# A change to a kernel

A Trainium2 kernel in raw Bass. Each change is traced through the code before it is run; then its result is given, and at the end why.

## The inputs

From the reference program:

~~~python
D_MODEL = 1024
BATCH = 1
SEQ = 512
DEPTH = 2
N_EVEN = (DEPTH + 1) // 2
N_ODD = DEPTH // 2
DN_ALPHA = (2 * DEPTH) ** 0.25
DN_BETA = (8 * DEPTH) ** -0.25
LN_EPS = 1e-5
RWKV_WIDTH = D_MODEL // 2
RWKV_HEAD_DIM = 64
RWKV_HEADS = RWKV_WIDTH // RWKV_HEAD_DIM
W_LORA = 64
A_LORA = 64
G_LORA = 128
RWKV_GN_EPS = 64e-5
RWKV_COLS = 3 * RWKV_WIDTH + W_LORA + A_LORA + G_LORA
RWKV_SPLITS = [RWKV_WIDTH, 2 * RWKV_WIDTH, 3 * RWKV_WIDTH, 3 * RWKV_WIDTH + W_LORA, 3 * RWKV_WIDTH + W_LORA + A_LORA]
LRU_WIDTH = D_MODEL // 2
LRU_BLOCKS = 8
LRU_BLOCK = LRU_WIDTH // LRU_BLOCKS
LRU_C = 8.0
LRU_CONV = 4
EVEN_IN = RWKV_COLS + 2 * LRU_WIDTH
EVEN_MIX = RWKV_WIDTH + LRU_WIDTH
CONF_WIDTH = D_MODEL // 2
CONF_CONV = 31
SSM_INNER = D_MODEL
SSM_HEAD_DIM = 64
SSM_HEADS = SSM_INNER // SSM_HEAD_DIM
SSM_GROUPS = 2
SSM_HEADS_PER_GROUP = SSM_HEADS // SSM_GROUPS
SSM_STATE = 128
SSM_CONV = 4
SSM_CHUNK = 128
SSM_XBC = SSM_INNER + 2 * SSM_GROUPS * SSM_STATE
N_MEM = 256
~~~

The reference program's inputs, by name, type and shape:

~~~text
x: float32 [1, 512, 1024]
mem: float32 [1, 256, 1024]
ev_w_in: float32 [1, 1024, 2816]
ev_mu: float32 [1, 1792]
ev_w0: float32 [1, 512]
ev_w2: float32 [1, 64, 512]
ev_a0: float32 [1, 512]
ev_a2: float32 [1, 64, 512]
ev_g2: float32 [1, 128, 512]
ev_k_k: float32 [1, 512]
ev_k_a: float32 [1, 512]
ev_r_k: float32 [1, 8, 64]
ev_gn_g: float32 [1, 512]
ev_gn_b: float32 [1, 512]
ev_lru_conv_w: float32 [1, 4, 512]
ev_lru_conv_b: float32 [1, 512]
ev_lru_wa: float32 [1, 8, 64, 64]
ev_lru_ba: float32 [1, 512]
ev_lru_wx: float32 [1, 8, 64, 64]
ev_lru_bx: float32 [1, 512]
ev_lru_lam: float32 [1, 512]
ev_w_out: float32 [1, 1024, 1024]
od_w_in: float32 [1, 1024, 3600]
od_cf_conv_w: float32 [1, 31, 512]
od_cf_conv_b: float32 [1, 512]
od_cf_ln_g: float32 [1, 512]
od_cf_ln_b: float32 [1, 512]
od_ssm_conv_w: float32 [1, 4, 1536]
od_ssm_conv_b: float32 [1, 1536]
od_dt_bias: float32 [1, 16]
od_a_log: float32 [1, 16]
od_d_skip: float32 [1, 16]
od_ssm_norm_g: float32 [1, 1024]
od_w_out: float32 [1, 1536, 1024]
xa_wq: float32 [2, 1024, 1024]
xa_wk: float32 [2, 1024, 1024]
xa_wv: float32 [2, 1024, 1024]
xa_wo: float32 [2, 1024, 1024]
ffn_w1: float32 [2, 1024, 4096]
ffn_w2: float32 [2, 4096, 1024]
ln_mix_g: float32 [2, 1024]
ln_mix_b: float32 [2, 1024]
ln_mem_g: float32 [2, 1024]
ln_mem_b: float32 [2, 1024]
ln_ffn_g: float32 [2, 1024]
ln_ffn_b: float32 [2, 1024]
~~~

## The kernel

This version passes the check below. Parts that the changes do not touch are left out, as marked.

~~~python
from collections import deque
from contextlib import ExitStack
import concourse.bass as bass
from concourse import mybir
F32 = mybir.dt.float32
F32R = mybir.dt.float32r
ALU = mybir.AluOpType
ACT = mybir.ActivationFunctionType
AX_X = mybir.AxisListType.X
P = 128
T = 512
D = 1024
KD = D // P
NT = T // P
MEM = 256
HALF = 512
CHUNK = 1024
W_SLOTS = 3
PAD = 4
PW = PAD + T
ALPHA = 4.0 ** 0.25
# ... lines 22 to 25 left out
QUARTERS = 4
# ... lines 27 to 32 left out
POOL_TAPS = 14
# ... lines 34 to 42 left out
for _l in range(2):
# ... lines 44 to 48 left out
FIRST = {}
_n = 0
for _name, _count in STREAM:
    FIRST[_name] = _n
# ... lines 53 to 60 left out
VEC = {}
# ... lines 62 to 66 left out
TILES = []
for _l in range(2):
    if _l == 0:
# ... lines 70 to 72 left out
        for _v in range(1, 6):
            TILES += [(f"ryt0_{_v}", 1), (f"ryt1_{_v}", 1)]
            TILES += [(f"rz0_{_v}", 2 if _v < 5 else 1), (f"rz1_{_v}", 2 if _v < 5 else 1)]
        TILES += [("rgt0", 2), ("rtw0", 2), ("rgt1", 2), ("rtw1", 2), ("rg", 4), ("rat0", 2), ("rrho0", 2), ("rat1", 2),
                  ("rrho1", 2)]
        TILES += [("rst", 4), ("ro", 4)]
        TILES += [("out0", 4), ("rback", 4), ("out0", 4)]
    else:
# ... lines 81 to 83 left out
                    24: [("sbt", 2), ("scb", 2)], 25: [("free cacc", 3), ("sst", 2), ("cmean", 1)],
                    26: [("sst", 2), ("yoff", 2)], 27: [("sst", 2), ("csum", 1)], 28: [("yoff", 2), ("crb", 1), ("sbc0", 2)]}
        for _i in range(29):
            TILES += INSERTED.get(_i, []) + [(PLACE1[_i][0], 1)]
        TILES += [("yoff", 2)]
        for _h in range(8):
# ... lines 90 to 97 stand in the diff
    if _l == 0:
        TILES += [("lnt0_2", 8)]
BANK = {}
AFTER = {}
TILE_OWNER = []
_made = {}
_free = deque(range(8))
_last = [None] * 8
for _name, _count in TILES:
# ... lines 107 to 118 left out
TILES = [_tile for _tile in TILES if _tile[0] != "free cacc"]
# ... lines 120 to 138 left out
def build(nc, x_tok, x_feat, mem_feat, weights, vectors, lora, lru_w, ln_rows, out):
    with ExitStack() as ctx:
# ... lines 141 to 156 left out
        act_hi = sb("act_hi", [P, 12, T], F32R)
        act_lo = sb("act_lo", [P, 12, T], F32R)
        aux_at = place["at"]
        aux_hi = sb("aux_hi", [P, 8, T], F32R)
        aux_lo = sb("aux_lo", [P, 8, T], F32R)
        k_hi = sb("k_hi", [P, 8, MEM], F32R)
        k_lo = sb("k_lo", [P, 8, MEM], F32R)
        v_hi = sb("v_hi", [P, 2, D], F32R)
        v_lo = sb("v_lo", [P, 2, D], F32R)
        stage = sb("stage", [P, 8, T])
# ... lines 167 to 186 left out
        small = sb("small", [P, 256])
# ... lines 188 to 201 left out
        ALPHA_ = [pair("alpha0", after_p0, 0), pair("alpha1", after_p0, 1)]
# ... lines 203 to 205 left out
        NBT = [pair("nbt0", h_at, 0), pair("nbt1", h_at, 1)]
# ... lines 207 to 272 left out
        def S(name):
            if name not in sems:
                sems[name] = ctx.enter_context(nc.semaphore(name))
            return sems[name]
# ... lines 277 to 279 left out
        def bank(stg, i):
            return ps[BANK[stg, i]]
        def of(stg, suffix, n):
            return S(FAMILY[stg] + suffix), BEFORE[stg] + n
        def made(kind, n):
            return S("mixer_mm"), MADE[kind][n - 1]
        def out_sem(stg, n):
            return of(stg, "_out", RELEASED.get((stg, n), n))
# ... lines 288 to 294 left out
        def _(sp):
            sp.dma_start(stage[:, 0:2], x_feat[:, 0:2]).then_inc(S("x_in0"), 16)
            sp.dma_start(w_raw[:, 0], weights[0]).then_inc(landed[0], 16)
            for i in range(1, 4):
                sp.dma_start(stage[:, 2 * i:2 * i + 2], x_feat[:, 2 * i:2 * i + 2]).then_inc(S(f"x_in{i}"), 16)
            sp.dma_start(w_raw[:, 1], weights[1]).then_inc(landed[1], 16)
            sp.dma_start(vec[:], vectors).then_inc(S("vec_in"), 16)
            sp.dma_start(lora_sb[:], lora).then_inc(S("const_in"), 16)
            sp.dma_start(lru_sb[:], lru_w).then_inc(S("const_in"), 16)
            ln_at = {FIRST["out0"] + 6: 0, FIRST["up0_0"] + 2: 1, FIRST["down0_3"] + 1: 2,
                     FIRST["out1"] + 9: 3, FIRST["up1_0"] + 2: 4, FIRST["down1_3"] + 1: 5}
            for c in range(2, N_CHUNKS):
                if c >= W_SLOTS:
                    sp.wait_ge(S("w_split"), c - W_SLOTS + 1)
                sp.dma_start(w_raw[:, c % W_SLOTS], weights[SOURCE[c]]).then_inc(landed[c % W_SLOTS], 16)
                if c == FIRST["out0"] + 2:
                    sp.wait_ge(S("rst_mm"), 1)
                    sp.dma_start(h[:], x_tok).then_inc(S("h_in"), 16)
                if c in ln_at:
                    n = ln_at[c]
                    if n == 0:
                        sp.wait_ge(S("mix_done"), 1)
                    if n:
                        sp.wait_ge(S("h_ready"), NT * n)
                    sp.dma_start(gb[:], ln_rows[n:n + 1].to_broadcast([P, 2, D])).then_inc(S("gb_in"), 16)
                if c == FIRST["in1"] + 8:
                    sp.wait_ge(S("h_ready"), NT * 3)
                    sp.dma_start(spill, h[:]).then_inc(S("h_out"), 16)
                if c == FIRST["out1"] + 2:
# ... lines 324 to 334 stand in the diff
            sp.wait_ge(S("stored"), 16 * NT)
        @block.gpsimd
        def _(pool):
            def fill(t, value):
                pool.memset(t, value).then_inc(S("pool_step"), 1)
                fill.n += 1
# ... lines 341 to 390 left out
            pool.memset(small[:, 250:251], GN_EPS).then_inc(S("masks"), 1)
# ... lines 392 to 427 left out
            pool.wait_ge(S("mix_done"), 1)
# ... lines 429 to 455 left out
        def _(pe):
            def take(stg, i):
                if AFTER[stg, i]:
                    pe.wait_ge(*out_sem(*AFTER[stg, i]))
                return bank(stg, i)
            def mm3(o, whi, wlo, xhi, xlo, first, last):
                pe.matmul(o, whi, xlo, start=first, stop=False)
                pe.matmul(o, wlo, xhi, start=False, stop=False)
                return pe.matmul(o, whi, xhi, start=False, stop=last)
            def feature_major(stg, count, xhi, xlo, n, ready=None, between={}, place=None):
                banks = {}
                def piece(i, k):
                    c = FIRST[stg] + i
                    s = c % W_SLOTS
                    if k == 0:
                        banks[i] = take(*place[i]) if place else take(stg, i)
                        pe.wait_ge(S("w_split"), c + 1)
                    cols = slice(k * P, k * P + P)
                    last = mm3(banks[i][:, 0:n], w_hi[:, s, cols], w_lo[:, s, cols], xhi[:, k, 0:n], xlo[:, k, 0:n],
                               k == 0, k == KD - 1)
                    if k == KD - 1:
                        last.then_inc(S("chunk_done"), 1)
                first = 0
                if ready:
                    for k in range(KD + 1):
                        if k < KD:
                            pe.wait_ge(*ready(k))
                            piece(0, k)
                        if k:
                            piece(1, k - 1)
                    first = 2
                for i in range(first, count):
                    if i in between:
                        between[i]()
                    for k in range(KD):
                        piece(i, k)
            def token_major(stg, tiles, kts, xhi, xlo, ready=None, between=None, by_token=False, slot=range(12)):
                n_half = kts // 2
                for half in range(2):
                    o = [take(stg, half * tiles + t) for t in range(tiles)]
                    c0 = FIRST[stg] + half * n_half
                    def product(k, t):
                        s, kk = (c0 + k // 2) % W_SLOTS, k % 2
                        cols = slice(kk * HALF, kk * HALF + HALF)
                        tok = slice(t * P, t * P + P)
                        return mm3(o[t][:, 0:HALF], xhi[:, slot[k], tok], xlo[:, slot[k], tok], w_hi[:, s, cols],
                                   w_lo[:, s, cols], k == 0, k == kts - 1)
                    together = 2 if by_token and half else 1
                    for i in range(n_half - together):
                        pe.wait_ge(S("w_split"), c0 + i + 1)
                        for k in (2 * i, 2 * i + 1):
                            if between and half == 0 and k in between:
                                between[k]()
                            if ready and half == 0:
                                pe.wait_ge(*ready(k))
                            for t in range(tiles):
                                last = product(k, t)
                        last.then_inc(S("chunk_done"), 1)
                    pe.wait_ge(S("w_split"), c0 + n_half)
                    for t in range(tiles):
                        for k in range(kts - 2 * together, kts):
                            if ready and half == 0 and t == 0:
                                pe.wait_ge(*ready(k))
                            last = product(k, t)
                            if t == tiles - 1 and k % 2:
                                last.then_inc(S("chunk_done"), 1)
                        if t < tiles - 1:
                            last.then_inc(S("tokens_mm"), 1)
# ... lines 524 to 530 left out
            def low_rank(b):
# ... lines 532 to 537 left out
                for name, rows in (("rdec", slice(0, 64)), ("ra", slice(64, 128))):
                    for j in range(2):
                        o = take(f"{name}{b}", j)
                        col = slice((2 * b + j) * P, (2 * b + j) * P + P)
# ... lines 542 to 556 left out
            def within_chunks(b):
# ... lines 558 to 579 left out
                pe.wait_ge(*out_sem(f"rtok{b}", 8))
# ... lines 581 to 590 left out
            def level_y(b, v):
                n = 1 << v
                o = take(f"ryt{b}_{v}", 0)
                pe.wait_ge(*(out_sem(f"rz{b}_{v - 1}", 2) if v > 1 else (S("r_x0"), 2 * b + 2)))
# ... lines 595 to 599 left out
            def level_z(b, v):
                n = 1 << v
                x_, y_ = NBH[b], yt_(b, v)
                pe.wait_ge(*out_sem(f"ryt{b}_{v}", 1))
# ... lines 604 to 616 left out
            def transitions(b, part):
                if part:
                    pe.wait_ge(*out_sem(f"rgt{b}", 2))
# ... lines 620 to 637 left out
                for j in range(2):
                    o = take(f"rtw{b}", j)
                    if part == 0:
                        pe.wait_ge(*out_sem(f"rw{b}", j + 1))
# ... lines 642 to 644 left out
            def scan():
# ... lines 646 to 703 left out
                for b in range(2):
                    pe.wait_ge(*out_sem(f"rtw{b}", 2))
# ... lines 706 to 708 left out
                for b in range(2):
                    pe.wait_ge(*out_sem(f"rat{b}", 2))
                    pe.wait_ge(*out_sem(f"rrho{b}", 2))
# ... lines 712 to 720 left out
            def even_back():
                pe.wait_ge(S("ro_out"), 2 * NT)
# ... lines 723 to 734 left out
            def even_mixer():
                def project(n):
                    feature_major(IN0[n][0], IN0[n][1], act_hi, act_lo, T,
                                  ready=(lambda k: (S("x_split"), k // 2 + 1)) if n == 0 else None)
# ... lines 739 to 760 left out
                for b in range(2):
                    pe.wait_ge(*out_sem(f"rz{b}_5", 1))
# ... lines 763 to 801 left out
            def dt_last():
                o = take("slast", 0)
                pe.wait_ge(*out_sem("stok", 2))
# ... lines 805 to 831 left out
            def chunk_states(c):
                pe.wait_ge(*out_sem("sbt", c // 2 + 1))
# ... lines 834 to 838 left out
            def from_states(c):
                for g in range(2):
                    pe.wait_ge(*out_sem("sst", 2 * c - 2 + g + 1))
# ... lines 842 to 890 left out
            def to_features(l, which):
                n = 3 * l + which
                for t in range(NT):
                    if t < NT - 1:
                        pe.wait_ge(S("ln_rows"), (NT - 1) * n + t + 1)
                    else:
                        pe.wait_ge(S("ln_last"), n + 1)
                    for k in range(KD):
                        o = take(f"lnt{l}_{which}", k) if t == 0 else bank(f"lnt{l}_{which}", k)
                        last = pe.transpose(o[:, t * P:t * P + P], h[:, t, k * P:k * P + P], ident[:])
                        if t == NT - 1:
                            last.then_inc(S("lnt_mm"), 1)
            def attention(l):
                pe.wait_ge(S("mem_split"), l + 1)
                memv = [a[:].rearrange("p a t -> p (a t)")[:, 0:8 * MEM].rearrange("p (a t) -> p a t", a=8)
                        for a in (aux_hi, aux_lo)]
# ... lines 907 to 917 stand in the diff
                            hd = 2 * hp + q
                            for k in range(2):
                                last = mm3(o[:, q * MEM:q * MEM + MEM], aux_hi[:, 2 * hd + k, tok],
# ... lines 921 to 929 stand in the diff
                            for m in range(2):
                                n = 2 * q + m
# ... lines 932 to 949 stand in the diff
                                  ready=(lambda k: of(f"lnt{l}_1", "_out", k + 1)) if q == 0 else None)
                    token_major(f"down{l}_{q}", NT, KD, aux_hi, aux_lo,
                                ready=lambda k, q=q: of(f"up{l}_{q}", "_lo", k + 1), by_token=q == QUARTERS - 1)
            for l in range(2):
                if l == 0:
                    even_mixer()
                else:
                    feature_major("in1", 29, act_hi, act_lo, T, ready=lambda k: of("lnt0_2", "_out", k + 1),
                                  between={13: dt_tokens, 18: dt_last, 20: lambda: values_to_tokens(0),
# ... lines 959 to 962 left out
                token_major(f"out{l}", NT, 8 if l == 0 else 12, act_hi, act_lo,
                            ready=lambda k, l=l: (S("mix_lo"), 8 * l + k + 1),
                            between={2: lambda: square_sums(1), 4: lambda: square_roots(1)} if l else {3: even_back},
# ... lines 966 to 972 left out
        def _(act):
            n_split = [0]
            n_step = [0]
            def step(ins):
                n_step[0] += 1
                ins.then_inc(S("act_step"), 1)
                act.wait_ge(S("act_step"), n_step[0])
            counts = {"in_out": 14}
            def done(ins, name):
                counts[name] = counts.get(name, 0) + 1
                ins.then_inc(S(name), 1)
                act.wait_ge(S(name), counts[name])
            def split(upto):
                while n_split[0] < min(upto, N_CHUNKS):
                    c = n_split[0]
                    s = c % W_SLOTS
                    act.wait_ge(landed[s], 16 * (c // W_SLOTS + 1))
                    if c >= W_SLOTS:
                        act.wait_ge(S("chunk_done"), c - W_SLOTS + 1)
                    act.activation(w_hi[:, s], w_raw[:, s], ACT.Copy).then_inc(S("w_hi_done"), 1)
                    n_split[0] += 1
            def chunk(stg, i):
                c = FIRST[stg] + i
                split(c + W_SLOTS)
                act.wait_ge(S("chunk_done"), c + 1)
# ... lines 998 to 1037 left out
            for i in range(22):
# ... lines 1039 to 1041 left out
                if i < 14:
                    done(act.activation(p0[:, tile, PAD:PW], bank(stg, n)[:], ACT.Identity, bias=0.0,
                                        scale=omu[:, tile:tile + 1]), "r_in")
# ... lines 1045 to 1073 left out
            def tokens(b):
                k_, v_ = (p0[:, 4 * m + 2 * b:4 * m + 2 * b + 2, PAD:PW] for m in (1, 2))
                act.wait_ge(S("rbon_out"), 2 * b + 2)
                for n in range(8):
                    act.wait_ge(*made("rtok", 8 * b + n + 1))
                    dst = (ALPHA_[b], NBT[b], k_, v_)[n // 2]
# ... lines 1080 to 1149 left out
            split(FIRST["out0"] + 1 + W_SLOTS)
            for jj in range(4):
                act.wait_ge(S("r_mix"), jj + 1)
                done(act.activation(act_hi[:, 4 + jj], p0[:, jj, PAD:PW], ACT.Copy), "mix_hi")
            def ln_std(n):
                step(act.activation(small[:, 252:253], small[:, 251:252], ACT.Sqrt))
# ... lines 1156 to 1162 stand in the diff
                        done(act.activation(h[:, t], h[:, t], ACT.Identity, bias=lnmv[:, t, 1:2],
                                            scale=lnsd[:, t:t + 1]), "ln_rows")
                    if n % 3 == 0 and t == NT - 2:
                        split(FIRST[f"k{n // 3}"] + 1 + W_SLOTS)
            def feature_hi(l, which, k):
                stg = f"lnt{l}_{which}"
                c = 8 * (3 * l + which) + k
                act.wait_ge(*of(stg, "_mm", k + 1))
                done(act.activation(act_hi[:, k], bank(stg, k)[:], ACT.Identity, bias=V("lnb", c), scale=V("lng", c)),
                     "lnt_hi")
                if k % 2:
                    if k > 1:
# ... lines 1175 to 1180 stand in the diff
                done(act.activation(memv, stage[:].rearrange("p a t -> p (a t)")[:, 0:8 * MEM], ACT.Copy), "mem_hi")
            def attention(l):
                ln_std(3 * l)
                split(FIRST[f"k{l}"] + W_SLOTS)
                for i in range(8):
                    chunk(f"k{l}", i)
                    copy_hi(f"k{l}", i, k_hi[:, i], MEM)
                for half in range(2):
                    for i in range(4):
                        for k in range(4 * half + i + (half + i > 0), min(4 * half + i + 2, KD)):
                            feature_hi(l, 0, k)
# ... lines 1192 to 1220 stand in the diff
                split(FIRST[f"up{l}_0"] + 2)
                for k in range(KD):
                    feature_hi(l, 1, k)
            def mlp(l):
                for q in range(QUARTERS):
                    for i in range(8):
                        chunk(f"up{l}_{q}", i)
                        n = 8 * q + i
                        done(act.activation(stage[:, n % 2], bank(f"up{l}_{q}", i)[:], ACT.Relu), "up_out")
                        act.wait_ge(*of(f"up{l}_{q}", "_sq", i + 1))
                        done(act.activation(aux_hi[:, i], stage[:, 2 + n % 2], ACT.Copy), "up_hi")
                    for i in range(8 if q < 3 else 7):
                        (chunk if i < 6 or q < 3 else ahead)(f"down{l}_{q}", i)
                ln_std(3 * l + 2)
                if l == 0:
# ... lines 1236 to 1242 stand in the diff
            for k in range(KD):
                feature_hi(0, 2, k)
            def conf_product(n):
                j, k = divmod(n, POOL_TAPS)
                src = cu[:, j, CP - (CONF_TAPS - 1) + k:CP - (CONF_TAPS - 1) + k + T]
                added = (POOL_TAPS - 1) * j + k
                if k == 0:
# ... lines 1250 to 1252 left out
                    done(act.activation(cacc2[:, j % 2], src, ACT.Copy, scale=V("ccw", j)), "c_prod")
# ... lines 1254 to 1257 left out
            def conf_first(j):
                act.wait_ge(S("cval_out"), j + 1)
                act.wait_ge(*out_sem(*AFTER["cacc", j]))
                at = CP - (CONF_TAPS - 1) + POOL_TAPS
                done(act.activation(bank("cacc", j)[:], cu[:, j, at:at + T], ACT.Identity, bias=V("ccb", j),
                                    scale=V("ccw", 4 * POOL_TAPS + j)), "c_first")
            def ssd_first(m):
                if m >= 2:
                    act.wait_ge(S("s_conv"), m - 1)
                done(act.activation(sconv[:, m % 2], bank("xbc", m)[:], ACT.Identity, bias=V("scb", m),
                                    scale=V("scw", 36 + m)), "s_first")
# ... lines 1269 to 1271 left out
            for i in range(29):
# ... lines 1273 to 1276 left out
                elif stg == "dtin":
                    done(act.activation(p1[0:16, DT, PAD:PW], bank(stg, n)[0:16], ACT.Identity,
                                        bias=vec[0:16, VEC["dtb"]:VEC["dtb"] + 1]), "dtin_out")
# ... lines 1280 to 1283 left out
                if i == 3:
                    act.wait_ge(S("h_ready"), NT * 3)
# ... lines 1286 to 1329 left out
                if i == 26:
                    act.wait_ge(*made("c", 2))
                    done(act.activation(small[:, CROOT:CROOT + 4], bank("csum", 0)[:, 0:4], ACT.Sqrt, bias=eps[:, 0:1],
                                        scale=1.0 / 512), "csum_out")
            split(FIRST["out1"] + W_SLOTS)
            def decays(hp):
                for n in (2 * hp, 2 * hp + 1):
# ... lines 1337 to 1339 left out
                    for c in range(NSC):
                        cols = slice(c * SC, c * SC + SC)
                        at = NEGATED + 16 * c + n
                        ins = act.activation(mt(n)[:, cols], bank(f"sbc{hp}", n % 2)[:, cols], ACT.Exp,
                                             bias=small[:, at:at + 1])
# ... lines 1345 to 1350 left out
            def root(g):
                act.wait_ge(*made("rsum", g + 1))
                at = RROOT + 4 * g
                done(act.activation(small[:, at:at + 4], bank(f"rsum{g}", 0)[:, 0:4], ACT.Sqrt, bias=eps[:, 0:1],
                                    scale=1.0 / 512), "rsum_out")
# ... lines 1356 to 1358 left out
            for j in range(4):
                act.wait_ge(S("crb_out"), 1)
                step(act.activation(cacc[:, j], cacc[:, j], ACT.Silu, bias=V("clb", j), scale=V("clg", j)))
                done(act.activation(act_hi[:, j], cacc[:, j], ACT.Copy), "mix_hi")
# ... lines 1363 to 1367 left out
                if hp == 5:
                    root(0)
            mix_hi(4, 8)
            split(FIRST["out1"] + 1 + W_SLOTS)
            root(1)
# ... lines 1373 to 1378 stand in the diff
            mlp(1)
        @block.vector
        def _(dve):
            n_split = [0]
            n_step = [0]
            def step(ins, lag=0):
                n_step[0] += 1
                ins.then_inc(S("dve_step"), 1)
                if n_step[0] > lag:
                    dve.wait_ge(S("dve_step"), n_step[0] - lag)
            counts = {}
            def done(ins, name):
                counts[name] = counts.get(name, 0) + 1
                ins.then_inc(S(name), 1)
                dve.wait_ge(S(name), counts[name])
            def f(ap):
                return ap.bitcast(F32)
            def split(upto):
                while n_split[0] < min(upto, N_CHUNKS):
                    c = n_split[0]
                    s = c % W_SLOTS
                    dve.wait_ge(S("w_hi_done"), c + 1)
                    dve.tensor_tensor(w_lo[:, s], w_raw[:, s], f(w_hi[:, s]), ALU.subtract).then_inc(S("w_split"), 1)
                    n_split[0] += 1
            def chunk(stg, i):
                c = FIRST[stg] + i
                split(c + W_SLOTS)
                dve.wait_ge(S("chunk_done"), c + 1)
            def ahead(stg, i):
                split(FIRST[stg] + i + W_SLOTS)
            def tt(o, a, b_, op):
                return dve.tensor_tensor(o, a, b_, op)
            def stt(o, a, s, b_, op0, op1):
                return dve.scalar_tensor_tensor(out=o, in0=a, scalar=s, in1=b_, op0=op0, op1=op1)
            MUL, ADD, SUB = ALU.mult, ALU.add, ALU.subtract
# ... lines 1414 to 1422 left out
            def scaled_keys(b):
                for j in range(2):
                    ins = dve.tensor_scalar(NBT[b][:, j], p0[:, 4 + 2 * b + j, PAD:PW], V("kk", 2 * b + j), None, MUL)
# ... lines 1426 to 1466 left out
            def convolution(j):
                x_ = p0[:, 14 + j]
                step(dve.tensor_scalar(lc[:, j], x_[:, 1:1 + T], V("lcw", j), V("lcb", j), MUL, ADD))
                for k in range(1, 4):
                    ins = stt(lc[:, j], x_[:, 1 + k:1 + k + T], V("lcw", 4 * k + j), lc[:, j], MUL, ADD)
# ... lines 1472 to 1543 left out
            def level_y(b, v):
# ... lines 1545 to 1547 left out
                dst = yt_(b, v).rearrange("p j (g b u) -> p (j g) b u", b=32 // n, u=2 * n)[:, :, :, n:2 * n]
# ... lines 1549 to 1638 left out
            done(dve.tensor_copy(small[:, 255:256], small[:, 254:255]), "mix_done")
            n_rows = [0]
            def scale_rows(n, t):
                l, which = divmod(n, 3)
                dve.wait_ge(*of(f"lnt{l}_{which}", "_mm", 8))
# ... lines 1644 to 1647 left out
            def normalise(n, t):
                dve.wait_ge(S("ln_std"), NT * n + t + 1)
                step(dve.reciprocal(lnsd[:, t:t + 1], lnsd[:, t:t + 1]))
                row, mean, scale = h[:, t], lnmv[:, t, 0:1], lnsd[:, t:t + 1]
# ... lines 1652 to 1659 left out
            def residual(stg, half, first, final=None):
                cols = slice(half * HALF, half * HALF + HALF)
                for t in range(NT):
                    if t < NT - 1:
                        n_rows[0] += 1
                        dve.wait_ge(S("tokens_mm"), n_rows[0])
                    else:
                        dve.wait_ge(S("chunk_done"), FIRST[stg] + (half + 1) * dict(STREAM)[stg] // 2)
                    if first:
                        ins = stt(h[:, t, cols], h[:, t, cols], ALPHA, bank(stg, half * NT + t)[:], MUL, ADD)
                    else:
                        ins = tt(h[:, t, cols], h[:, t, cols], bank(stg, half * NT + t)[:], ADD)
                    done(ins, FAMILY[stg] + "_out")
                    if final is not None:
# ... lines 1674 to 1680 stand in the diff
                if final is not None and half:
                    if final % 3 == 0:
                        split(FIRST[f"k{final // 3}"] + 1 + W_SLOTS)
                    normalise(final, NT - 1)
                    if final % 3 == 1:
                        split(FIRST[f"up{final // 3}_0"] + 2)
                    if final == 2:
                        split(FIRST["in1"] + 2)
            ln_n = [0]
            def feature_lo(l, which, k):
                stg = f"lnt{l}_{which}"
                c = 8 * (3 * l + which) + k
                dve.wait_ge(*of(stg, "_hi", k + 1))
                tmp = stage[:, 6 + k % 2]
                if k % 2:
                    dve.wait_ge(S("lnt_sum"), 4 * ln_n[0] + k // 2 + 1)
                    ln_n[0] += k == KD - 1
# ... lines 1698 to 1700 left out
            def memory(l):
                dve.wait_ge(S("mem_hi"), l + 1)
                n8 = 8 * MEM
                done(tt(aux_lo[:].rearrange("p a t -> p (a t)")[:, 0:n8], stage[:].rearrange("p a t -> p (a t)")[:, 0:n8],
                        f(aux_hi[:].rearrange("p a t -> p (a t)")[:, 0:n8]), SUB), "mem_split")
            def attention(l):
                split(FIRST[f"k{l}"] + W_SLOTS)
                for i in range(8):
                    chunk(f"k{l}", i)
                    dve.wait_ge(*of(f"k{l}", "_hi", i + 1))
                    done(tt(k_lo[:, i], bank(f"k{l}", i)[:, 0:MEM], f(k_hi[:, i]), SUB), "k_out")
                for half in range(2):
                    for i in range(4):
                        for k in range(4 * half + i + (half + i > 0), min(4 * half + i + 2, KD)):
                            feature_lo(l, 0, k)
                        chunk(f"v{l}", 4 * half + i)
                    n_rows[0] += 1
                    for m in range(2):
# ... lines 1719 to 1729 stand in the diff
                                           bank(f"s{l}", n)[:].rearrange("p (q m) -> p q m", q=2), AX_X, ALU.max))
                    done(dve.tensor_scalar(small[:, 128 + 2 * n:130 + 2 * n], small[:, 160 + 2 * n:162 + 2 * n],
                                           -1.0 / 16, None, MUL), "p_max")
                def probs(n):
                    dve.wait_ge(*of(f"s{l}", "_out", n + 1))
                    step(dve.reciprocal(small[:, 176 + 2 * n:178 + 2 * n], small[:, 144 + 2 * n:146 + 2 * n]))
                    for q in range(2):
                        pr = stage[:, n, q * MEM:q * MEM + MEM]
                        ins = dve.tensor_scalar(pr, pr, small[:, 176 + 2 * n + q:177 + 2 * n + q], None, MUL)
                        if q:
# ... lines 1740 to 1763 stand in the diff
                        if half == 0:
                            scale_rows(3 * l, i)
                            shift_rows(3 * l, i)
                    residual(f"wo{l}", half, True, 3 * l + 1)
                for k in range(KD):
                    feature_lo(l, 1, k)
            def mlp(l):
                for q in range(QUARTERS):
                    for i in range(8):
                        chunk(f"up{l}_{q}", i)
                        n = 8 * q + i
                        dve.wait_ge(*of(f"up{l}_{q}", "_out", i + 1))
                        done(tt(stage[:, 2 + n % 2], stage[:, n % 2], stage[:, n % 2], MUL), "up_sq")
                        dve.wait_ge(*of(f"up{l}_{q}", "_hi", i + 1))
                        done(tt(aux_lo[:, i], stage[:, 2 + n % 2], f(aux_hi[:, i]), SUB), "up_lo")
                    for half in range(2):
                        at_end = half if q == QUARTERS - 1 else 0
                        for i in range(4 - at_end):
                            (chunk if i < 3 - at_end else ahead)(f"down{l}_{q}", 4 * half + i)
                            if q == 0 and half == 0:
                                scale_rows(3 * l + 1, i)
                                shift_rows(3 * l + 1, i)
                        residual(f"down{l}_{q}", half, q == 0, 3 * l + 2 if q == QUARTERS - 1 else None)
            dve.wait_ge(S("h_in"), 16)
# ... lines 1788 to 1794 stand in the diff
            mlp(0)
            for k in range(KD):
                feature_lo(0, 2, k)
            def conf_taps(first, last):
                for n in range(first, last):
                    j, k = divmod(n, DVE_TAPS)
# ... lines 1801 to 1808 left out
            def ssd_conv(m):
                x_, d_ = bank("xbc", m), sconv[:, m % 2]
                dve.wait_ge(S("s_first"), m + 1)
                for k in range(1, 4):
                    ins = stt(d_[:, k:T], x_[:, 0:T - k], V("scw", 12 * (3 - k) + m), d_[:, k:T], MUL, ADD)
# ... lines 1814 to 1822 left out
            def values(c):
                for q in range(2):
                    dve.wait_ge(*made("sxt", 2 * c + q + 1))
                    done(tt(by_head(xdt(c)[:, q * HALF:q * HALF + HALF]), by_head(bank("sxt", 2 * c + q)[:]),
                            bc(stm[:, 0, c, 8 * q:8 * q + 8], 64), MUL), "sxt_out")
            def next_state(c):
                for g in range(2):
                    dve.wait_ge(*out_sem("sst", 2 * c - 2 + g + 1))
# ... lines 1831 to 1843 left out
            for i in range(29):
# ... lines 1845 to 1848 left out
                if 2 <= i < 10 and i % 2 == 0:
                    j = i // 2 - 1
                    dve.wait_ge(S("cgate_out"), j + 1)
                    dve.wait_ge(S("chunk_done"), FIRST["in1"] + i)
# ... lines 1853 to 1879 left out
                if i == 25:
                    dve.wait_ge(*made("c", 1))
                    for j in range(4):
                        ins = stt(cacc[:, j], bank("cmean", 0)[:], -1.0 / 512, cacc[:, j], MUL, ADD)
# ... lines 1884 to 1901 left out
            def scores(hp):
                for n in (2 * hp, 2 * hp + 1):
                    dve.wait_ge(S("sbc_out"), n + 1)
                    done(tt(mt(n), mt(n), cbt[:, hp // 4], MUL), "s_mt")
# ... lines 1906 to 1922 left out
            for hp in range(8):
# ... lines 1924 to 1928 left out
                if hp < 6:
                    scores(hp + 2)
# ... lines 1931 to 1936 left out
            split(FIRST["out1"] + 1 + W_SLOTS)
            rstd(1)
            rms(1)
            mix_lo(8, 12)
            done(dve.tensor_copy(small[:, 255:256], small[:, 254:255]), "mix_done")
# ... lines 1942 to 1948 stand in the diff
                residual("out1", half, True, 3)
            attention(1)
            mlp(1)
_OUT = (1, T, D)
def kernel(**inputs):
    import numpy as _np
# ... lines 1955 to 1961 left out
    def by_token(w):
        k, _ = w.shape
# ... lines 1964 to 2021 left out
~~~

## The check

Each version is built for the chip and then run in the instruction-level simulator with its race detector on. The run must end, and the outputs must be finite and agree with the reference within bounds. A version can fail by a data race, a semaphore race, a deadlock, NaN or inf, wrong values, a read of memory that it has not written, or a refusal by the build. The simulator fills memory that was never written with NaN and refuses most reads of bytes that still belong to an earlier tile.

## Change 1, to the kernel above

~~~diff
--- before.py
+++ after.py
@@ -90,8 +90,9 @@
             TILES += [(f"sbc{_h + 1}", 2)] * (_h < 7) + [(f"sy{_h}", 1)]
             TILES += [("rsum0", 1)] * (_h == 4) + [("rbc0", 1)] * (_h == 6)
         TILES += [("out1", 4), ("rsum1", 1), ("rbc1", 1), ("out1", 4)]
-    TILES += [(f"k{_l}", 8), (f"lnt{_l}_0", 8), (f"v{_l}", 4), (f"q{_l}", 8), (f"s{_l}", 8),
-              (f"pt{_l}_0", 4), (f"pt{_l}_1", 4), (f"pv{_l}_0", 4), (f"pv{_l}_1", 4), (f"wo{_l}", 8),
+    TILES += [(f"k{_l}", 8), (f"lnt{_l}_0", 8), (f"v{_l}", 4), (f"q{_l}", 6), (f"s{_l}", 2),
+              (f"q{_l}", 1), (f"s{_l}", 2), (f"q{_l}", 1), (f"pt{_l}_0", 2), (f"s{_l}", 2), (f"pt{_l}_0", 2), (f"s{_l}", 2),
+              (f"pv{_l}_0", 2), (f"pt{_l}_1", 4), (f"pv{_l}_0", 2), (f"pv{_l}_1", 4), (f"wo{_l}", 8),
               (f"lnt{_l}_1", 8)]
     for _q in range(QUARTERS):
         TILES += [(f"up{_l}_{_q}", 8), (f"down{_l}_{_q}", 8)]
@@ -324,11 +325,6 @@
                     sp.wait_ge(S("h_out"), 16)
                     sp.wait_ge(*made("sy", 8))
                     sp.dma_start(h[:], spill).then_inc(S("h_back"), 16)
-                for l in range(2):
-                    if c == FIRST[f"out{l}"] + 6:
-                        sp.wait_ge(S("mix_done"), l + 1)
-                        sp.dma_start(stage[:].rearrange("p a t -> p (a t)")[:, 0:8 * MEM], mem_feat)\
-                            .then_inc(S("mem_in"), 16)
             for t in range(NT):
                 sp.wait_ge(S("out_rows"), t + 1)
                 sp.dma_start(out[:, t], h[:, t]).then_inc(S("stored"), 16)
@@ -907,11 +903,9 @@
                 feature_major(f"k{l}", 8, memv[0], memv[1], MEM)
                 to_features(l, 0)
                 token_major(f"v{l}", 2, KD, memv[0], memv[1])
-                feature_major(f"q{l}", 8, act_hi, act_lo, T, ready=lambda k: of(f"lnt{l}_0", "_out", k + 1))
-                pe.wait_ge(*out_sem(f"q{l}", 8))
-                pe.wait_ge(*out_sem(f"k{l}", 8))
-                for hp in range(2):
-                    for t in range(NT):
+                def scores(hp, first, last):
+                    pe.wait_ge(*of(f"q{l}", "_out", 4 * hp + 4))
+                    for t in range(first, last):
                         o = take(f"s{l}", 4 * hp + t)
                         tok = slice(t * P, t * P + P)
                         for q in range(2):
@@ -921,9 +915,8 @@
                                            aux_lo[:, 2 * hd + k, tok], k_hi[:, 2 * hd + k], k_lo[:, 2 * hd + k],
                                            k == 0, k == 1)
                         last.then_inc(S("s_mm"), 1)
-                pe.wait_ge(*out_sem(f"v{l}", 4))
-                for hp in range(2):
-                    for t in range(NT):
+                def probs_to_memory(hp, first, last):
+                    for t in range(first, last):
                         pe.wait_ge(S("p_ready"), 8 * l + 4 * hp + t + 1)
                         o = take(f"pt{l}_{hp}", t)
                         for q in range(2):
@@ -932,18 +925,33 @@
                                 last = pe.transpose(o[:, n * P:n * P + P],
                                                     stage[:, 4 * hp + t, q * MEM + m * P:q * MEM + m * P + P], ident[:])
                         last.then_inc(S("pt_mm"), 1)
-                for hp in range(2):
+                def values(hp, q):
                     pe.wait_ge(*out_sem(f"pt{l}_{hp}", 4))
-                    for q in range(2):
-                        for dt in range(2):
-                            o = take(f"pv{l}_{hp}", 2 * q + dt)
-                            col = slice((2 * hp + q) * 256 + dt * P, (2 * hp + q) * 256 + dt * P + P)
-                            for m in range(2):
-                                last = mm3(o[:], v_hi[:, m, col], v_lo[:, m, col], act_hi[:, 4 + 4 * hp + 2 * q + m],
-                                           act_lo[:, 4 + 4 * hp + 2 * q + m], m == 0, m == 1)
-                            last.then_inc(S("pv_mm"), 1)
-                pe.wait_ge(*out_sem(f"pv{l}_1", 4))
-                token_major(f"wo{l}", NT, KD, act_hi, act_lo, by_token=True)
+                    for dt in range(2):
+                        o = take(f"pv{l}_{hp}", 2 * q + dt)
+                        col = slice((2 * hp + q) * 256 + dt * P, (2 * hp + q) * 256 + dt * P + P)
+                        for m in range(2):
+                            last = mm3(o[:], v_hi[:, m, col], v_lo[:, m, col], act_hi[:, 4 + 4 * hp + 2 * q + m],
+                                       act_lo[:, 4 + 4 * hp + 2 * q + m], m == 0, m == 1)
+                        last.then_inc(S("pv_mm"), 1)
+                def scores_between(first):
+                    if first == 0:
+                        pe.wait_ge(*out_sem(f"k{l}", 8))
+                    scores(0, first, first + 2)
+                feature_major(f"q{l}", 8, act_hi, act_lo, T, ready=lambda k: of(f"lnt{l}_0", "_out", k + 1),
+                              between={6: lambda: scores_between(0), 7: lambda: scores_between(2)})
+                probs_to_memory(0, 0, 2)
+                scores(1, 0, 2)
+                probs_to_memory(0, 2, 4)
+                scores(1, 2, 4)
+                pe.wait_ge(*out_sem(f"v{l}", 4))
+                values(0, 0)
+                probs_to_memory(1, 0, 4)
+                values(0, 1)
+                values(1, 0)
+                values(1, 1)
+                token_major(f"wo{l}", NT, KD, act_hi, act_lo, ready=lambda k: of(f"pv{l}_{k // 4}", "_out", k % 4 + 1),
+                            by_token=True)
             def mlp(l):
                 for q in range(QUARTERS):
                     feature_major(f"up{l}_{q}", 8, act_hi, act_lo, T,
@@ -1156,7 +1164,7 @@
                 for t in range(NT):
                     act.wait_ge(S("ln_var"), NT * n + t + 1)
                     done(act.activation(lnsd[:, t:t + 1], lnmv[:, t, 1:2], ACT.Sqrt, bias=eps[:, 0:1]), "ln_std")
-                    if n % 3 == 0 and t == 0:
+                    if n % 3 == 0 and t == 2:
                         split(FIRST[f"k{n // 3}"] + W_SLOTS)
                     if n < 5 and t < NT - 1:
                         act.wait_ge(S("ln_shift"), (NT - 1) * n + t + 1)
@@ -1175,6 +1183,9 @@
                         act.wait_ge(*of(stg, "_out", k - 1))
                     done(act.activation(stage[:, 7], bank(stg, k)[:], ACT.Identity, bias=V("lnb", c), scale=V("lng", c)),
                          "lnt_sum")
+            def memory_in(l):
+                act.wait_ge(S("mix_done"), l + 1)
+                act.dma_start(stage[:].rearrange("p a t -> p (a t)")[:, 0:8 * MEM], mem_feat).then_inc(S("mem_in"), 16)
             def memory(l):
                 act.wait_ge(S("mem_in"), 16 * (l + 1))
                 memv = aux_hi[:].rearrange("p a t -> p (a t)")[:, 0:8 * MEM]
@@ -1192,29 +1203,41 @@
                         chunk(f"v{l}", 4 * half + i)
                     for m in range(2):
                         copy_hi(f"v{l}", 2 * half + m, v_hi[:, m, half * HALF:half * HALF + HALF])
+                def exps(first, last):
+                    for n in range(first, last):
+                        act.wait_ge(S("p_max"), 8 * l + n + 1)
+                        for q in range(2):
+                            ins = act.activation(stage[:, n, q * MEM:q * MEM + MEM],
+                                                 bank(f"s{l}", n)[:, q * MEM:q * MEM + MEM], ACT.Exp,
+                                                 bias=small[:, 128 + 2 * n + q:129 + 2 * n + q], scale=1.0 / 16,
+                                                 accum_out=small[:, 144 + 2 * n + q:145 + 2 * n + q])
+                            if q == 0:
+                                step(ins)
+                            else:
+                                done(ins, "s_out")
+                def probs_hi(hp, first, last):
+                    for t in range(first, last):
+                        act.wait_ge(*of(f"pt{l}_{hp}", "_mm", t + 1))
+                        done(act.activation(act_hi[:, 4 + 4 * hp:8 + 4 * hp, t * P:t * P + P],
+                                            bank(f"pt{l}_{hp}", t)[:].rearrange("p (a t) -> p a t", a=4), ACT.Copy), "pt_hi")
+                def values_hi(hp, first, last):
+                    for n in range(first, last):
+                        act.wait_ge(*of(f"pv{l}_{hp}", "_mm", n + 1))
+                        done(act.activation(act_hi[:, 4 * hp + n], bank(f"pv{l}_{hp}", n)[:], ACT.Copy), "pv_hi")
                 for i in range(8):
                     chunk(f"q{l}", i)
                     copy_hi(f"q{l}", i, aux_hi[:, i])
+                    if i in (5, 6):
+                        exps(2 * i - 10, 2 * i - 8)
                 split(FIRST[f"wo{l}"] + W_SLOTS)
-                for n in range(8):
-                    act.wait_ge(S("p_max"), 8 * l + n + 1)
-                    for q in range(2):
-                        ins = act.activation(stage[:, n, q * MEM:q * MEM + MEM], bank(f"s{l}", n)[:, q * MEM:q * MEM + MEM],
-                                             ACT.Exp, bias=small[:, 128 + 2 * n + q:129 + 2 * n + q], scale=1.0 / 16,
-                                             accum_out=small[:, 144 + 2 * n + q:145 + 2 * n + q])
-                        if q == 0:
-                            step(ins)
-                        else:
-                            done(ins, "s_out")
-                for hp in range(2):
-                    for t in range(NT):
-                        act.wait_ge(*of(f"pt{l}_{hp}", "_mm", t + 1))
-                        done(act.activation(act_hi[:, 4 + 4 * hp:8 + 4 * hp, t * P:t * P + P],
-                                       bank(f"pt{l}_{hp}", t)[:].rearrange("p (a t) -> p a t", a=4), ACT.Copy), "pt_hi")
-                for hp in range(2):
-                    for n in range(4):
-                        act.wait_ge(*of(f"pv{l}_{hp}", "_mm", n + 1))
-                        done(act.activation(act_hi[:, 4 * hp + n], bank(f"pv{l}_{hp}", n)[:], ACT.Copy), "pv_hi")
+                probs_hi(0, 0, 2)
+                exps(4, 6)
+                probs_hi(0, 2, 4)
+                exps(6, 8)
+                values_hi(0, 0, 2)
+                probs_hi(1, 0, 4)
+                values_hi(0, 2, 4)
+                values_hi(1, 0, 4)
                 for i in range(7):
                     (chunk if i < 6 else ahead)(f"wo{l}", i)
                 ln_std(3 * l + 1)
@@ -1236,7 +1259,9 @@
                     split(FIRST["in1"] + 2)
             for i in range(8):
                 (chunk if i < 7 else ahead)("out0", i)
-                if i == 6:
+                if i == 2:
+                    memory_in(0)
+                if i == 4:
                     memory(0)
             attention(0)
             mlp(0)
@@ -1373,6 +1398,8 @@
             mix_hi(8, 12)
             for i in range(12):
                 (chunk if i < 11 else ahead)("out1", i)
+                if i == 5:
+                    memory_in(1)
                 if i == 7:
                     memory(1)
             attention(1)
@@ -1674,7 +1701,7 @@
                         step(dve.bn_stats(lnst[:, t, 6 * half:6 * half + 6], h[:, t, cols]))
                         if half:
                             done(dve.bn_aggr(lnmv[:, t], lnst[:, t]), "ln_var")
-                            if final % 3 == 0 and t == 1:
+                            if final % 3 == 0 and t == 2:
                                 split(FIRST[f"k{final // 3}"] + W_SLOTS)
                             if t:
                                 normalise(final, t - 1)
@@ -1719,11 +1746,6 @@
                         cols = slice(half * HALF, half * HALF + HALF)
                         dve.wait_ge(*of(f"v{l}", "_hi", 2 * half + m + 1))
                         done(tt(v_lo[:, m, cols], bank(f"v{l}", 2 * half + m)[:], f(v_hi[:, m, cols]), SUB), "v_out")
-                for i in range(8):
-                    chunk(f"q{l}", i)
-                    dve.wait_ge(*of(f"q{l}", "_hi", i + 1))
-                    done(tt(aux_lo[:, i], bank(f"q{l}", i)[:], f(aux_hi[:, i]), SUB), "q_out")
-                split(FIRST[f"wo{l}"] + W_SLOTS)
                 def row_max(n):
                     dve.wait_ge(*of(f"s{l}", "_mm", n + 1))
                     step(dve.tensor_reduce(small[:, 160 + 2 * n:162 + 2 * n],
@@ -1740,24 +1762,47 @@
                             done(ins, "p_ready")
                         else:
                             step(ins)
-                for n in range(9):
-                    if n < 8:
-                        row_max(n)
-                    if n:
-                        probs(n - 1)
-                for hp in range(2):
-                    for t in range(NT):
+                def probs_lo(hp, first, last):
+                    for t in range(first, last):
                         dve.wait_ge(*of(f"pt{l}_{hp}", "_hi", t + 1))
                         dst = slice(t * P, t * P + P)
                         at = slice(4 + 4 * hp, 8 + 4 * hp)
-                        ins = tt(act_lo[:, at, dst], bank(f"pt{l}_{hp}", t)[:].rearrange("p (a t) -> p a t", a=4),
-                                 f(act_hi[:, at, dst]), SUB)
-                        done(ins, "pt_out")
-                for hp in range(2):
-                    for n in range(4):
+                        done(tt(act_lo[:, at, dst], bank(f"pt{l}_{hp}", t)[:].rearrange("p (a t) -> p a t", a=4),
+                                f(act_hi[:, at, dst]), SUB), "pt_out")
+                def values_lo(hp, first, last):
+                    for n in range(first, last):
                         dve.wait_ge(*of(f"pv{l}_{hp}", "_hi", n + 1))
                         i = 4 * hp + n
                         done(tt(act_lo[:, i], bank(f"pv{l}_{hp}", n)[:], f(act_hi[:, i]), SUB), "pv_out")
+                for i in range(8):
+                    chunk(f"q{l}", i)
+                    dve.wait_ge(*of(f"q{l}", "_hi", i + 1))
+                    done(tt(aux_lo[:, i], bank(f"q{l}", i)[:], f(aux_hi[:, i]), SUB), "q_out")
+                    if i == 5:
+                        row_max(0)
+                        row_max(1)
+                    if i == 6:
+                        probs(0)
+                        probs(1)
+                        row_max(2)
+                        row_max(3)
+                split(FIRST[f"wo{l}"] + W_SLOTS)
+                probs(2)
+                probs(3)
+                probs_lo(0, 0, 2)
+                row_max(4)
+                row_max(5)
+                probs_lo(0, 2, 4)
+                probs(4)
+                probs(5)
+                row_max(6)
+                row_max(7)
+                probs(6)
+                probs(7)
+                values_lo(0, 0, 2)
+                probs_lo(1, 0, 4)
+                values_lo(0, 2, 4)
+                values_lo(1, 0, 4)
                 for half in range(2):
                     for i in range(4 - half):
                         (chunk if i < 3 - half else ahead)(f"wo{l}", 4 * half + i)
@@ -1788,7 +1833,7 @@
             for half in range(2):
                 for i in range(4):
                     (chunk if i < 3 else ahead)("out0", 4 * half + i)
-                    if half and i == 2:
+                    if half and i == 0:
                         memory(0)
                 residual("out0", half, True, 0)
             attention(0)
@@ -1942,7 +1987,7 @@
             for half in range(2):
                 for i in range(6):
                     (chunk if i < 5 else ahead)("out1", 6 * half + i)
-                    if half and i == 2:
+                    if half and i == 1:
                         memory(1)
                 if half == 0:
                     dve.wait_ge(S("h_back"), 16)
~~~

### Trace

1. The hunks in order.
- TILES: the `q`, `s`, `pt`, `pv` entries are interleaved.
- SP: the `mem_feat` load and its `mix_done` wait are removed.
- PE attention: `scores`, `probs_to_memory`, `values` and `scores_between` are called interleaved; `wo` gets `ready`.
- ACT `ln_std`: the k split moves from t == 0 to t == 2.
- ACT: a new `memory_in` issues the load into `stage`.
- ACT attention: exps, probs_hi and values_hi are interleaved.
- ACT out0/out1: `memory_in` at 2 and 5; `memory(0)` at 4 instead of 6.
- DVE `residual`: the k split moves from t == 1 to t == 2.
- DVE attention: row_max, probs, probs_lo and values_lo are interleaved.
- DVE out loops: `memory` is called at chunk 4 (was 6) and chunk 7 (was 8).

2. Bank order. PE takes q0-5, s0-1, q6, s2-3, q7, pt0 0-1, s4-5, pt0 2-3, s6-7, pv0 0-1, pt1 0-3, pv0 2-3, pv1 0-3, wo. TILES lists 6,2,1,2,1,2,2,2,2,2,4,2,4 = 32 tiles in that order. The allocation loop is left out; under a plain rotation of eight, q6 follows q0, pt0_0 follows q4, s4 follows s0, pv0_2 follows s6 and wo2 follows pv0_2. Each of those releases comes from ACT or DVE work that precedes any need for the new tile.

3. Are the score operands ready? `scores(0, …)` reads aux slots 2*hd+k = 0..3 and waits for q_out 4. `scores(1, …)` reads 4..7 and waits for q_out 8. `k_out` 8 is awaited at first == 0. Closed.

4. Could the interleaving inside attention lock up?
- At i = 5 DVE finishes q_out 6, then `row_max(0)` waits for s_mm 1. PE issues s0 before q6 and needs only q_out 4, k_out and the bank. ACT's `exps(0, 2)` waits for p_max 1 and 2, which DVE gives without needing ACT again.
- At i = 6 `probs(0)` needs s_out 1, already given, and `row_max(2)` needs s_mm 3, which PE gives before q7.
- In the tail, PE's pt0 0-1 need p_ready 1-2, s4 needs q_out 8 and s_out 1, and pt0 2-3 need p_ready 3-4 from DVE's `probs(2)` and `probs(3)`. `exps(4, 6)` on ACT comes after `probs_hi(0, 0, 2)`, and DVE's row_max 4-5 come after `probs_lo(0, 0, 2)`; both advance.
- At the end `values(1, 0)` needs pt1 out 4, which `probs_lo(1, 0, 4)` gives. No cycle here.

5. Is act_hi overwritten while it is read? `probs_hi(0, 0, 2)` writes slots 4..7 after pt_mm 1, behind all q products. The Trainium skill's TensorE page says matmuls start and complete in program order. `values_hi(1, …)` writes 4..7 after pv_mm for hp = 1, behind the pv0 readers. Writes of slots 0..3 also come after the q products. In `wo`, `ready` for k = 0..7 asks for pv0 then pv1 counts, each slot's `_lo`, which follows its `_hi`. Closed.

6. The moved load. `memory_in` keeps `mix_done` >= l+1, and ACT has by then waited for chunk_done of out0_2 (out1_5 in layer 1). The old SP point implied only that out0_0 was done. ACT is a HWDGE queue, so the issue is legal, and `mem_in` is counted in 16s with one load in flight. The wait lost on SP also stood ahead of the gb load at out1+9. That load still needs w_split >= out1+7. DVE splits out1_6 in `chunk("out1", 4)`, after its own `mix_done`, so the order survives.

7. `memory(0)` at chunk 4 on both engines: ACT waits only for its own load, then DVE waits for `mem_hi` 1. PE is past `even_back` (k = 3). Closed by `act.wait_ge(S("chunk_done"), c + 1)` inside `chunk`.

8. The moved splits. Can DVE's at t == 2 always get its `w_hi_done`? First, which chunk is missing. In layer 0 ACT and DVE both end the out0 loop with `ahead("out0", 7)`. DVE's body is `split(FIRST[stg] + i + W_SLOTS)`, upto FIRST[out0]+10. out0 has 8 chunks and k0 comes next in PE's use, so upto is FIRST[k0]+2: k chunks 0 and 1. ACT's `ahead` is not printed; its calls pair with DVE's. `split(FIRST["k0"] + W_SLOTS)` adds k chunk 2, so DVE really waits for `w_hi_done` = FIRST[k0]+3.

9. ACT, `ln_std(0)`:
- t = 0: ln_var 1, sqrt, ln_std 1, no split now, wait for ln_shift 1.
- t = 1: ln_var 2, ln_std 2, no split, wait for ln_shift 2 (`n < 5 and t < NT - 1`).
- t = 2: ln_var 3, ln_std 3, and only here the split that makes k chunk 2's hi part.

10. DVE, `residual("out0", 1, True, 0)`:
- t = 0: ln_var 1.
- t = 1: ln_var 2, then `normalise(0, 0)`, which frees ACT's t = 0.
- t = 2: ln_var 3, then `split(FIRST["k0"] + W_SLOTS)`, and only after it `normalise(final, t - 1)`, that is row 1.
The split waits for k chunk 2's `w_hi_done`. ACT reaches it only after ln_shift 2.

11. Who gives ln_shift 2? Its increment is in left-out lines. But the ACT activation behind that wait reads `scale=lnsd[:, t:t + 1]` and `bias=lnmv[:, t, 1:2]`, and the reciprocal of `lnsd` is printed inside `normalise`. The signal for row 1 must therefore follow `normalise(0, 1)`, whichever engine raises it. DVE has not issued that call.

12. So DVE waits for ACT's hi of k chunk 2, and ACT waits for DVE's `normalise` of row 1. Could an earlier ACT split have covered k chunk 2? The printed ACT calls between the out0 loop and `ln_std(0)` include none: `attention` starts with `ln_std(3 * l)`, and its own split stands after that. The old pair, ACT at t = 0 and DVE at t = 1, had ACT split before its ln_shift 1 wait, one row ahead of DVE. The new pair has lost that row.

13. PE cannot break the cycle: it waits in `to_features(0, 0)` or in the k product for `w_split`, and neither ACT nor DVE is waiting on PE here. The cycle holds on every schedule and is met in layer 0, before attention starts. No earlier race or bad read was found. The forecast is a hang.

Verdict before the run: it deadlocks (chance of passing: 5 in 100).

### Result

The version deadlocked.

~~~text
DeadlockException: Deadlock detected!
simulate(): machine quiescent with 45 timeline(s) still parked — deadlock:
  core 0 I-11573: parked on SemWait { wait: SyncWait { sync_type: semaphore, id: 233, ant_name: Some("ln_shift"), wait_mode: sem_ge_imm, wait_value: Some(2), wait_reg: None }, receive_overhead_ns: 8 }
  core 0 I-14565: parked on SemWait { wait: SyncWait { sync_type: semaphore, id: 213, ant_name: Some("w_hi_done"), wait_mode: sem_ge_imm, wait_value: Some(33), wait_reg: None }, receive_overhead_ns: 7 }
  core 0 I-214: parked on SemWait { wait: SyncWait { sync_type: semaphore, id: 109, ant_name: Some("w_split"), wait_mode: sem_ge_imm, wait_value: Some(33), wait_reg: None }, receive_overhead_ns: 0 }
  core 0 I-4075: parked on SemWait { wait: SyncWait { sync_type: semaphore, id: 109, ant_name: Some("w_split"), wait_mode: sem_ge_imm, wait_value: Some(33), wait_reg: None }, receive_overhead_ns: 29 }
[cut]
~~~

## Trying a fix

Steps 9 to 12 found it: `ln_shift` 2 is ACT's wait before its split, and `w_hi_done` 33 is DVE's wait for k chunk 2, hence FIRST[k0] = 30. PE's `w_split` 33 follows. ACT's split must precede its `ln_shift` 2 wait; DVE's later place can stay.

~~~diff
--- before.py
+++ after.py
@@ -1165,5 +1165,5 @@
                     act.wait_ge(S("ln_var"), NT * n + t + 1)
                     done(act.activation(lnsd[:, t:t + 1], lnmv[:, t, 1:2], ACT.Sqrt, bias=eps[:, 0:1]), "ln_std")
-                    if n % 3 == 0 and t == 2:
+                    if n % 3 == 0 and t == 1:
                         split(FIRST[f"k{n // 3}"] + W_SLOTS)
                     if n < 5 and t < NT - 1:
~~~

At t == 1 ACT needs only `ln_shift` 1, which DVE's `normalise(0, 0)` gives before DVE's split at t == 2. The split's other needs, the landed chunk and the last out0 `chunk_done`, come from SP and PE without a return to either engine. Layer 1 takes the same path. The remaining risk is a hidden fault in the moved `stage` load, the earlier `memory` calls or the interleaved attention; a recount of their waits and banks found none, though overlays are left out. Chance of passing: 85 in 100.

The patched version passed the check.

The run confirms that ACT's split at t == 1 ends the deadlock; the version was not run on a chip. It cures the fault and gives up one row of ACT's delay.

"needs only `ln_shift` 1" is false: ACT also needs `ln_var` 2. That `normalise(0, 0)` gives `ln_shift` 1 is inferred from left-out lines. "must precede" is too strong: by the printed order of waits, calling `normalise` for row 1 before DVE's split at t == 2 would end this cycle too. Hunks were not tested alone.

## Why change 1 failed

The deciding rule comes from the code and the message: an engine passes its own waits in order, and these two need each other. In the passing kernel before the change, ACT split at t == 0, ahead of every `ln_shift` wait of that norm.

A chip would hang too: the Trainium skill's page on debugging hangs names unsatisfiable semaphore waits as a cause. Not run there.

The trace in hindsight. The forecast was right, and by the real cause, which steps 8 to 12 decided.

Step 13 left open whether PE waits in `to_features(0, 0)` or in the k product. It is the k product: `attention` issues it first, and its chunk 2 needs `w_split` 33, so `to_features(0, 0)` cannot be reached. The "before attention starts" of step 13 is false: ACT is parked in the `ln_std(0)` that opens its `attention(0)`, and PE is inside its own `attention(0)`; of the three, DVE alone is still in `residual`.

Step 2 assumed a plain bank rotation over left-out lines; its 32 tiles recount correctly. Step 8 inferred ACT's `ahead`, and step 11 inferred the unseen `ln_shift` increment from `lnsd`; the results agree with both. The patched version keeps the interleaving and the moved load and passed, so the check found no further fault in what steps 3 to 7 cover.

To carry over. When a change moves paired work on two engines to a later loop trip, write each engine's waits and signals for that trip in issue order, and check that each signal the producer still needs from the consumer, directly or through another engine, is given before the consumer waits for the producer.
